# A change to a kernel

A Trainium2 kernel in raw Bass. Each change is traced through the code before it is run; then its result is given, and at the end why.

## The inputs

From the reference program:

~~~python
D_MODEL = 2048
BATCH = 1
SEQ = 256
DEPTH = 2
CHUNK = 64
N_LEFT_CHUNKS = 8
BAND = (N_LEFT_CHUNKS + 1) * CHUNK
A_HEADS = 16
A_HEAD_DIM = 64
A_WIDTH = A_HEADS * A_HEAD_DIM
MAX_REL = 128
N_REL = 2 * MAX_REL + 1
S5_WIDTH = D_MODEL // 2
S5_GROUP = 16
S5_GROUPS = S5_WIDTH // S5_GROUP
S5_STATE = 64
DT_MIN = 0.001
DT_MAX = 0.1
C_HEADS = 16
C_HEAD_DIM = 128
C_WIDTH = C_HEADS * C_HEAD_DIM
Q_BLOCK = 128
EVEN_MIX = A_WIDTH + S5_WIDTH
W_IN_EVEN = 3 * A_WIDTH + S5_WIDTH + A_WIDTH + S5_WIDTH
W_IN_ODD = 3 * C_WIDTH + C_WIDTH + C_HEADS
N_EVEN = (DEPTH + 1) // 2
N_ODD = DEPTH // 2
EPS = 1e-6
N_EVEN_2 = (DEPTH + 1) // 2
N_ODD_2 = DEPTH // 2
NORM_EPS = 1e-6
NEG_INF = -1e30
FORCE_SCORE = 1e30
TINY = 1e-30
D_A = D_MODEL
A_DK = 128
A_HEADS_2 = D_A // 128
A_DV = D_A // A_HEADS_2
A_QK = A_HEADS_2 * A_DK
A_CHUNK = 64
D_B = D_MODEL
B_HEADS = 16
B_DH = D_B // B_HEADS
B_KV = 4
B_HPG = B_HEADS // B_KV
B_KVW = B_KV * B_DH
CMP_LEN = 32
CMP_STRIDE = 16
SEL_LEN = 64
def setup_inputs(seed=0):
    out = dict(first_inputs(seed))
    for name, value in second_inputs(seed + 1).items():
        if name != "x":
            out[name + "_2"] = value
    return out
def setup_inputs(seed=0):
    import zlib
    import numpy as np
    out = dict(_drawn_inputs(seed))
    spreads = {}
    factors = {'norm_even_g': 3.808,
     's5_lambda_re': 64.0,
     's5_lambda_im': 33.88,
     's5_log_dt': 34.128,
     's5_b_re': 47.48,
     's5_b_im': 48.336,
     's5_c_re': 47.368,
     's5_c_im': 48.808,
     'w_glu': 3.265,
     'b_glu': 33.26,
     'norm_odd_g': 8.0}
    for name, (base, spread) in spreads.items():
        noise = np.random.default_rng([zlib.crc32(name.encode()), seed]).standard_normal(out[name].shape)
        drawn = base * np.exp(spread * noise) if base else spread * noise
        out[name] = __import__('jax').numpy.asarray(drawn.astype(out[name].dtype))
    for name, factor in factors.items():
        out[name] = (out[name] * factor).astype(out[name].dtype)
    return out
~~~

## The kernel

This version passes the check below. Parts that the changes do not touch are left out, as marked.

~~~python
from contextlib import ExitStack
import math
import numpy as np
import concourse.bass as bass
from concourse import mybir
F32 = mybir.dt.float32
U32 = mybir.dt.uint32
ALU = mybir.AluOpType
ACT = mybir.ActivationFunctionType
AX_X = mybir.AxisListType.X
P = 128
T = 256
D = 2048
KT = D // P
HALF = P
RING = 7
SLOTS = 10
TILES = 16
SLOT = TILES * P
HALF_SLOT = SLOT // 2
CREDIT = 12
PAIRS = 8
HEADS = 16
GROUPS = 4
HPG = 4
NCMP = 15
CMP_LEN, CMP_STRIDE = 32, 16
RGB = 10
CHUNK = 64
# ... lines 30 to 46 left out
def columns(spec):
    out, at = {}, 0
# ... lines 49 to 52 left out
PARAMS, N_PARAMS = columns([
# ... lines 54 to 57 left out
RG_COLS = dict(w=0, b=4, ba=5, bi=6, lam=7)
CONSTS, N_CONSTS = columns([
# ... lines 60 to 77 left out
class Load:
    def __init__(self, slot, src, width, freed, others=0):
        self.slot, self.src, self.width, self.freed, self.others = slot, src, width, freed, others
class Phase:
    def __init__(self, turns, units, loads, scratch=()):
        self.turns, self.units, self.loads, self.scratch = turns, units, loads, scratch
class Fast:
    def __init__(self, ph, pairs, kh, first):
        self.ph, self.pairs, self.kh, self.first = ph, pairs, kh, first
def plan(phases):
    units = 0
    landed = [0] * SLOTS
    last = [0] * SLOTS
    for ph in phases:
        ph.base = units
        per = [0] * SLOTS
        for ld in ph.loads:
            per[ld.slot] += 16 * (1 + ld.others)
        so_far = [0] * SLOTS
        prev = {}
        for ld in ph.loads:
            so_far[ld.slot] += 16 * (1 + ld.others)
            ld.land0 = landed[ld.slot] + so_far[ld.slot]
            ld.land_per = per[ld.slot]
            ld.free0 = ph.base + prev[ld.slot] if ld.slot in prev else last[ld.slot]
            final = [x for x in ph.loads if x.slot == ld.slot][-1].freed
            ld.free_later = (0, prev[ld.slot]) if ld.slot in prev else (-1, final)
            prev[ld.slot] = ld.freed
        ph.scratch_free = {s: last[s] for s in ph.scratch}
        for s in range(SLOTS):
            landed[s] += per[s] * ph.turns
            if s in prev:
                last[s] = ph.base + (ph.turns - 1) * ph.units + prev[s]
        units += ph.units * ph.turns
        for s in ph.scratch:
            last[s] = units
    return phases
def program(nc, a, out):
    with ExitStack() as ctx:
# ... lines 117 to 123 left out
        psum = ctx.enter_context(nc.psum_tensor("psum", [P, 8, 512], F32))
        bank = [psum[:, n, :] for n in range(8)]
# ... lines 126 to 128 left out
        mix = sb("mix", [P, 32, T])
# ... lines 130 to 160 left out
        w2 = sb("w2", [P, 2, T])
# ... lines 162 to 170 left out
        def tiles(name, n):
            return lambda i: a[name][ds(i, 1), n].rearrange("a p n -> (a p) n")
        even1 = Phase(PAIRS, 6, [Load(n, tiles("w_even1", n), SLOT, n + 1) for n in range(4)] +
                      [Load(6, None, 0, 6, 2)] +
                      [Load(n, tiles("w_even1", n), SLOT, n + 1) for n in range(4, 6)])
        glu = Phase(1, 8, [Load(n, tiles("w_glu", n), SLOT, 2 * n + 2) for n in range(4)])
        def four(name, slots):
            return [Load(slots[n], tiles(name, n), SLOT, (6, 7, 13, 14)[n]) for n in range(4)]
        pairs4 = ((0, 1, None), (2, 3, None))
        out1 = Phase(4, 14, four("w_out1", (4, 0, 1, 2)), (5, 6))
        forget = Phase(1, 1, [Load(7, tiles("w_forget", 0), KT * HEADS, 1)])
        odd1 = Phase(HEADS, 4, [Load((3, 4, 0, 1)[n], tiles("w_odd1", n), SLOT, n + 1) for n in range(4)])
        out2 = Phase(4, 14, four("w_out2", (2, 5, 3, 4)), (6, 7, 0))
# ... lines 184 to 191 stand in the diff
        rg = Phase(RGB, 5, [Load((0, 3, 1, 2)[n], tiles("w_rg", n), SLOT, (1, 2, 3, 5)[n]) for n in range(4)] +
                   [Load(7, tiles("w_rgg", 0), 8 * P, 4)])
# ... lines 194 to 200 stand in the diff
        mix_flat = mix[:, :, :].rearrange("p k t -> p (k t)")
        wides = [w[:, :, :].rearrange("p k t -> p (k t)") for w in (wide_a, wide_b, wide_c)]
        h_flat = h[:, :, :].rearrange("p k t -> p (k t)")
        ring_flat = ring[:, :, :].rearrange("p s n -> p (s n)")
        def at(slot, c0, c1):
            if slot < RING:
                return ring[:, slot, c0:c1]
            if slot == 7:
                return ring[:, 6, HALF_SLOT + c0:HALF_SLOT + c1]
            return mix_flat[:, (20, 24)[slot - 8] * T + c0:(20, 24)[slot - 8] * T + c1]
        def lower(slot):
            return at(slot, 0, HALF_SLOT)
        fast1.spare, fast1.spare_slots = [lower(5), at(5, HALF_SLOT, SLOT), lower(6)], (5, 5, 6)
        fast2.spare, fast2.spare_slots = [lower(6), lower(7), lower(0)], (6, 7, 0)
        fast3.spare, fast3.spare_slots = [lower(6), lower(7), lower(5)], (6, 7, 5)
        fast4.spare, fast4.spare_slots = [w[:, 2 * T:7 * T] for w in wides], ()
        def weights(f, q, part, j):
            n0, n1, more = f.pairs[q]
            if j < 8:
                c = ((part % 2) * 8 + j) * P
                return at(f.ph.loads[n1 if part // 2 else n0].slot, c, c + P)
            c = (part * (f.kh - 8) + j - 8) * P
            return at(f.ph.loads[more].slot, c, c + P)
        def pieces(f, q):
            n0, n1, more = f.pairs[q]
            lo, hi = (f.ph.loads[n].slot for n in (n0, n1))
# ... lines 227 to 240 left out
        sums4 = [sums_in(ring_flat[:, 4 * SLOT:4 * SLOT + 40 * P], 10)[:, f] for f in range(4)]
# ... lines 242 to 244 left out
        used = ctx.enter_context(nc.semaphore("used"))
# ... lines 246 to 250 left out
        def done(ph, i, unit):
            return ph.base + i * ph.units + unit
# ... lines 253 to 255 left out
        def tile(ph, n, t):
            return at(ph.loads[n].slot, t * P, (t + 1) * P)
# ... lines 258 to 265 left out
        sums_made, forms_made = signal("sums_made"), signal("forms_made")
        first_read, later_read = signal("first_read"), signal("later_read")
# ... lines 268 to 291 left out
        hq_tanh, hq_used, hv_ready, hg_tanh, hg_used = (signal(n) for n in (
# ... lines 293 to 297 left out
        ho_ready, ho_guess, ho_norm, ht_ready, h_mixed = (signal(n) for n in (
            "ho_ready", "ho_guess", "ho_norm", "ht_ready", "h_mixed"))
        gate_exp = signal("gate_exp")
        ckv_ready, cblk_ready, c_tanh, c_silu, c_out, c_kept = (signal(n) for n in (
            "ckv_ready", "cblk_ready", "c_tanh", "c_silu", "c_out", "c_kept"))
        nkv_ready, near_ready, cur_kv = signal("nkv_ready"), signal("near_ready"), signal("cur_kv")
        xb_ready, xc_ready, rg_pre, rg_r, rg_a, rg_v, rg_s, rgg_tanh, rgg_used, rg_mixed = (signal(n) for n in (
# ... lines 305 to 318 left out
        gates_sb = sb("gates_sb", [P, 2, 3 * HEADS])
# ... lines 320 to 335 left out
        def after(n):
            return n + CREDIT
# ... lines 338 to 345 left out
        def _(sp):
            def fill(ph, ld, i, first):
# ... lines 348 to 363 left out
                sp.dma_start(at(ld.slot, 0, ld.width), ld.src(i)).then_inc(landed[ld.slot], 16)
# ... lines 365 to 384 left out
        def _(pe):
            def product(ph, i, n, dst, k0=0, k1=KT, h_from=None):
                if k0 == 0:
                    wait_load(pe, ph, i, n)
                for k in range(k0, k1):
                    if h_from is not None:
                        pe.wait_ge(h_ready, after(h_from + k + 1))
                    mm = pe.matmul(dst[:, 0:T], tile(ph, n, k), h[:, k, :], start=k == 0, stop=k == KT - 1)
                if k1 == KT:
                    mm.then_inc(used, 1)
            def values(ph, i, n, dst):
                wait_load(pe, ph, i, n)
                for tt in range(2):
                    for k in range(KT):
                        mm = pe.matmul(dst[:, tt * P:(tt + 1) * P], h[:, k, tt * P:(tt + 1) * P], tile(ph, n, k),
                                       start=k == 0, stop=k == KT - 1)
# ... lines 401 to 404 left out
            def norm_of_squares(n):
                for k in range(KT):
                    if k % 4 == 0:
                        pe.wait_ge(squares, after(4 * n + k // 4 + 1))
                    mm = pe.matmul(bank[7][:, 0:T], ones, mix[:, k, :], start=k == 0, stop=k == KT - 1)
                mm.then_inc(sum_ready, 1)
            def block_products(f, i, q, lo, hi, sums, sums_needed, late=None, banks_free=()):
                ph, kh = f.ph, f.kh
# ... lines 413 to 440 stand in the diff
                pe.wait_ge(first_read, after(2 * g + 1))
                run(first, lambda j: weights(f, q, 1, j), lambda j: mix[:, hi[j], early], False)
                pe.wait_ge(forms_made, after(2 * g + 2))
                pe.wait_ge(later_read, after(5 * g + 2))
                run(second, form(2), lambda j: mix[:, hi[j], later], False)
                pe.wait_ge(sums_made, after(sums_needed))
# ... lines 447 to 456 stand in the diff
                                   start=True, stop=True)
                return mm
            def turn_probs(dst, src):
# ... lines 460 to 464 left out
            def pair(i, last):
# ... lines 466 to 488 left out
                wait_load(pe, even1, i, 4)
# ... lines 490 to 535 left out
            for b in range(8):
                pe.wait_ge(glu_t, after(b - 1))
                if b % 2 == 0:
                    wait_load(pe, glu, 0, b // 2)
# ... lines 540 to 549 left out
            wait_load(pe, forget, 0, 0)
            for k in range(KT):
                pe.wait_ge(h_ready, after(KT + k + 1))
# ... lines 553 to 583 left out
            def head(i, last):
# ... lines 585 to 605 left out
                product(hgrn, i, 3, bank[1], 4, 7)
# ... lines 607 to 609 left out
                pe.wait_ge(h_mixed, after(i))
                pe.matmul(bank[4][:, 0:P], wide_b[:, 7, 0:P], wide_b[:, 7, P:T], start=True, stop=True)\
                    .then_inc(att_far, 1)
                product(hgrn, i, 3, bank[1], 7, 9)
                pe.wait_ge(lv_used, after(8 * i + 8))
                pe.wait_ge(att_ready, after(i + 1))
                pe.wait_ge(hv_ready, after(i + 1))
                pe.matmul(bank[5][:, 0:P], small[:, 0:P], vN[:, 0:P], start=True, stop=True)
# ... lines 618 to 625 stand in the diff
                    mm = pe.transpose(bank[4][:, tt * P:(tt + 1) * P], w6[:, 0, 0, tt * P:(tt + 1) * P], ident)
                mm.then_inc(ht_ready, 1)
            product(hgrn, 0, 0, bank[0], h_from=3 * KT)
            with pe.Fori(0, HEADS - 1) as i:
# ... lines 630 to 658 stand in the diff
            pe.wait_ge(c_silu, after(2))
# ... lines 660 to 668 stand in the diff
                def finish(e, half):
                    n = 4 * i + e
                    if half == 0:
                        pe.wait_ge(p_ready, after(s_base + n + 1))
                        turn_probs(bank[4], prob[:, 0, :])
                        turn_probs(bank[7], prob[:, 1, :])
                        for tt in range(2):
                            mm = pe.transpose(bank[6][0:NCMP, T + tt * P:T + (tt + 1) * P], prob_c[:, tt, :], ident)
# ... lines 677 to 693 left out
                for e in range(HPG):
# ... lines 695 to 709 left out
                    for tt in range(2):
                        mm = pe.matmul(bank[6][:, tt * NCMP:(tt + 1) * NCMP], qT[:, tt * P:(tt + 1) * P],
                                       kc_cur[:, 0:NCMP], start=True, stop=True)
                    mm.then_inc(s_ready, 1)
                    product(nsa, i, 5 + 2 * e, bank[1], 4, KT)
                finish(HPG - 1, 0)
                if not last:
# ... lines 717 to 723 stand in the diff
            out_proj(fast3, 4, 0, range(8), range(8, 16), sums3a, 20, None, ((o_used, after(o_base + HEADS)),))
            out_proj(fast3, 4, 4, range(16, 24), range(24, 32), sums3b, 24)
            norm(2)
            with pe.Fori(0, RGB) as i:
                pe.wait_ge(xb_ready, after(2 * i))
                product(rg, i, 0, bank[0][:, 0:T], h_from=4 * KT)
                product(rg, i, 1, bank[1][:, 0:T])
                pe.wait_ge(rgg_used, after(i))
                product(rg, i, 2, bank[4][:, 0:T])
                pe.wait_ge(xc_ready, after(2 * i + 2))
                wait_load(pe, rg, i, 4)
                pe.wait_ge(rg_pre, after(i))
                for g in range(2):
                    for e in range(2):
                        for c in range(2):
                            mm = pe.matmul(bank[2 + g][:, e * T:(e + 1) * T], tile(rg, 4, 4 * g + 2 * e + c),
                                           w2[:, c, :], start=c == 0, stop=c == 1)
# ... lines 741 to 747 stand in the diff
            st = Steps(s, step_sem["act"])
            def norm(n):
                st.mark(s.activation(unused[:, :], ccol("eps"), ACT.Ln))
                st.settle()
                s.wait_ge(sum_ready, after(n + 1))
                st.mark(s.activation(rstd[:, :], bank[7][:, 0:T], ACT.Ln, bias=ccol("eps"), scale=1.0 / D))
                st.settle()
                s.activation(rstd[:, :], rstd[:, :], ACT.Exp, scale=-0.5).then_inc(rms_guess, 1)
            def block_reads(f, turns, first, squares):
                with s.Fori(0, turns) as n:
                    i = first + n
                    for q in range(2):
                        g = f.first + 2 * i + q
                        s.wait_ge(used, done(f.ph, i, 7 * q + 1))
                        s.wait_ge(later_read, after(5 * g - 1))
                        s.activation(kept, bank[3 * q][:, 0:P], ACT.Copy).then_inc(first_read, 1)
                        s.wait_ge(used, done(f.ph, i, 7 * q + 5))
# ... lines 765 to 775 left out
            s.activation(s5t[:, 0, :], pcol("log_dt"), ACT.Exp).then_inc(s5_act, 1)
            s.wait_ge(s5_mid, after(1))
            s.activation(s5[:, 0, 0:32], s5t[:, 1, :], ACT.Exp).then_inc(s5_act, 1)
            s.wait_ge(sp_in, after(1))
            st.mark(s.activation(rgt[:, 1, :], rgt[:, 0, :], ACT.Exp, scale=-1.0))
            s.activation(lbt[:, 1, :], lbt[:, 0, :], ACT.Exp).then_inc(sp_exp, 1)
# ... lines 782 to 784 left out
            for c in range(4):
                s.wait_ge(x_in[c], 16)
                s.activation(mix[:, 4 * c:4 * c + 4, :], x[:, 4 * c:4 * c + 4, :], ACT.Square).then_inc(squares, 1)
            s.wait_ge(con_in, 16)
            norm(0)
            turns = wide_a[:, :, :].rearrange("p (t c) n -> p t c n", c=2)
            trig = wide_c[:, :, :].rearrange("p (t c) n -> p t c n", c=2)
            with s.Fori(0, PAIRS) as i:
                s.wait_ge(used, done(even1, i, 1))
                s.wait_ge(y_used, after(i))
                s.activation(uT[:, :], bank[0][:, 0:T], ACT.Copy).then_inc(u_ready, 1)
                s.wait_ge(used, done(even1, i, 2))
                s.activation(qT[:, :], bank[1][:, 0:T], ACT.Copy, scale=64 ** -0.5).then_inc(q_ready, 1)
# ... lines 798 to 804 left out
                s.wait_ge(used, done(even1, i, 3))
                s.activation(kT[:, :], bank[0][:, 0:T], ACT.Copy).then_inc(k_ready, 1)
                s.wait_ge(used, done(even1, i, 4))
# ... lines 808 to 812 left out
                s.wait_ge(used, done(even1, i, 5))
                s.activation(gate[:, :], bank[0][:, 0:T], ACT.Tanh, scale=0.5).then_inc(za_tanh, 1)
# ... lines 815 to 817 left out
                s.wait_ge(used, done(even1, i, 6))
                s.activation(sq[:, 0, :], bank[1][:, 0:T], ACT.Tanh, scale=0.5).then_inc(zb_tanh, 1)
                s.wait_ge(gelu_in, after(i + 1))
                s.activation(sq[:, 1, :], w4[:, 1, :], ACT.Tanh, scale=GELU_S).then_inc(gelu_t, 1)
            for b in range(8):
                s.wait_ge(used, done(glu, 0, b + 1))
# ... lines 824 to 832 left out
            with s.Fori(0, HEADS) as i:
                s.wait_ge(used, done(odd1, i, 1))
                s.activation(qT[:, :], bank[0][:, 0:T], ACT.Copy, scale=P ** -0.5).then_inc(q_ready, 1)
                s.wait_ge(used, done(odd1, i, 2))
                s.activation(kT[:, :], bank[1][:, 0:T], ACT.Copy).then_inc(k_ready, 1)
                s.wait_ge(used, done(odd1, i, 3))
# ... lines 839 to 844 left out
                s.wait_ge(used, done(odd1, i, 4))
                s.activation(gate[:, :], bank[1][:, 0:T], ACT.Tanh, scale=0.5).then_inc(z_tanh, 1)
            block_reads(fast2, 4, 0, True)
            norm(2)
            for c in range(4):
                s.wait_ge(h_ready, after(2 * KT + 4 * c + 4))
                s.activation(mix[:, 4 * c:4 * c + 4, :], x[:, 4 * c:4 * c + 4, :], ACT.Square).then_inc(squares, 1)
            norm(3)
            with s.Fori(0, HEADS) as i:
                st.enter(i, 4)
                s.wait_ge(hf_in, after(i + 1))
                s.activation(w2[:, 1, :], w2[:, 0, :], ACT.Exp, scale=-1.0).then_inc(hf_exp, 1)
                s.wait_ge(hf_split, after(i + 1))
                st.mark(s.activation(w8[:, 0, :], w4[:, 0, :], ACT.Ln))
                s.activation(w8[:, 1, :], w4[:, 1, :], ACT.Ln, scale=1.0 / SPLIT).then_inc(hf_ln, 1)
                s.wait_ge(used, done(hgrn, i, 2))
                s.activation(gate[:, :], bank[1][:, 0:T], ACT.Tanh, scale=0.5).then_inc(hq_tanh, 1)
                s.wait_ge(span_low, after(i + 1))
                s.activation(wide_b[:, 0:4, :], wide_a[:, 0:4, :], ACT.Exp).then_inc(decay_low, 1)
                s.wait_ge(span_ready, after(12 * i + 12))
                s.activation(wide_b[:, 4:8, :], wide_a[:, 4:8, :], ACT.Exp).then_inc(decay_ready, 1)
                s.wait_ge(used, done(hgrn, i, 3))
                s.activation(vN[:, :], bank[0][:, 0:T], ACT.Copy).then_inc(hv_ready, 1)
# ... lines 868 to 870 left out
                for tt in range(2):
                    st.mark(s.activation(w6[:, 1, 0, tt * P:(tt + 1) * P], bank[5][:, tt * P:(tt + 1) * P], ACT.Square,
                                         accum_out=stat[:, 0, tt, 0:1]))
                st.settle()
                st.mark(s.activation(stat[:, 1, :, 0], stat[:, 0, :, 0], ACT.Ln, bias=ccol("eps"), scale=1.0 / P))
                st.settle()
                s.activation(stat[:, 2, :, 0], stat[:, 1, :, 0], ACT.Exp, scale=-0.5).then_inc(ho_guess, 1)
                s.wait_ge(used, done(hgrn, i, 4))
# ... lines 879 to 898 stand in the diff
            with s.Fori(0, GROUPS) as i:
                for n, (dst, b) in enumerate(((kT, 0), (vN, 1), (kT2, 0), (vN2, 1))):
                    s.wait_ge(used, done(nsa, i, n + 1))
                    s.activation(dst[:, :], bank[b][:, 0:T], ACT.Copy).then_inc(nkv_ready, 1)
                def keep_turned(e):
                    s.wait_ge(pt_ready, after(s_base + 4 * i + e + 1))
                    s.activation(probT_c[0:NCMP, :], bank[6][0:NCMP, T:2 * T], ACT.Copy)
                    s.activation(probT[:, 0, :], bank[4][:, 0:384], ACT.Copy).then_inc(pt_used, 1)
                    s.activation(probT[:, 1, :], bank[7][:, 0:384], ACT.Copy).then_inc(pt_used, 1)
                for e in range(HPG):
                    s.wait_ge(used, done(nsa, i, 5 + 2 * e))
                    s.activation(qT[:, :], bank[0][:, 0:T], ACT.Copy, scale=P ** -0.5).then_inc(q_ready, 1)
# ... lines 911 to 920 left out
                    s.wait_ge(used, done(nsa, i, 6 + 2 * e))
                    s.activation(gate[:, :], bank[1][:, 0:T], ACT.Tanh, scale=0.5).then_inc(z_tanh, 1)
# ... lines 923 to 926 left out
            with s.Fori(0, RGB) as i:
                for c in range(2):
                    s.wait_ge(used, done(rg, i, c + 1))
                    s.wait_ge(xc_ready, after(2 * i))
                    s.activation(xpad[:, c, 4:T + 4], bank[c][:, 0:T], ACT.Copy).then_inc(xb_ready, 1)
                s.wait_ge(used, done(rg, i, 4))
# ... lines 933 to 938 left out
                ins.then_inc(rg_pre, 1)
                s.wait_ge(rg_r, after(i + 1))
                for func, dst in ((ACT.Exp, w8), (ACT.Tanh, w9)):
                    for c in range(2):
                        ins = s.activation(dst[:, c, :], w5[:, c, :], func,
                                           scale=cur[:, 8 * c + RG_COLS["lam"]:8 * c + RG_COLS["lam"] + 1])
                ins.then_inc(rg_a, 1)
                s.wait_ge(rg_v, after(i + 1))
                s.activation(w6[:, 0, :, :], w3[:, :, :], ACT.Sqrt, scale=0.25).then_inc(rg_s, 1)
                s.wait_ge(used, done(rg, i, 5))
# ... lines 949 to 953 left out
        def _(g):
# ... lines 955 to 964 left out
            with g.Fori(0, HEADS) as i:
# ... lines 966 to 973 left out
                last = bv[:, :, 0, CHUNK - 1:CHUNK].to_broadcast([P, 2, CHUNK])
                g.tensor_tensor(dv[:, :, 0, :], last, bv[:, :, 0, :], ALU.subtract).then_inc(span_ready, 1)
# ... lines 976 to 995 left out
            g.wait_ge(c_kept, after(2))
            g.wait_ge(ho_ready, after(HEADS))
            o_base, s_base = PAIRS + HEADS, 2 * PAIRS + HEADS
            with g.Fori(0, GROUPS) as i:
# ... lines 1000 to 1003 left out
                g.tensor_copy(kc_cur[:, 0:NCMP], Kc[:, ds(NCMP * i, NCMP)]).then_inc(cur_kv, 1)
# ... lines 1005 to 1016 left out
        def _(v):
            st = Steps(v, step_sem["dve"])
            def then(instruction):
                st.mark(instruction)
                st.settle()
# ... lines 1022 to 1031 left out
            def sums(dst, lo, hi, before, only=range(4)):
                at_ = lambda x, n: x[:, :, n * P:(n + 1) * P]
                for n in only:
                    if n == 0:
                        ins = v.tensor_tensor(dst[0], at_(lo, 1), at_(hi, 1), ALU.add)
                    elif n == 1:
                        v.wait_ge(sums_made, after(before + 1))
# ... lines 1039 to 1041 left out
                    else:
                        v.wait_ge(sums_made, after(before + 2))
                        ins = v.tensor_tensor(dst[3], at_(hi, 0), dst[1], ALU.subtract)
                    ins.then_inc(sums_made, 1)
            def three_forms(f, i, q, first=False):
                for n in f.pairs[q]:
                    if n is not None:
                        v.wait_ge(landed[f.ph.loads[n].slot], f.ph.loads[n].land0 + i * f.ph.loads[n].land_per)
                if not first:
                    v.wait_ge(used, done(f.ph, i, 7 * q - 4))
                else:
                    for s in f.spare_slots[0:2]:
                        v.wait_ge(used, f.ph.scratch_free[s])
                for (b11, b21, b12, b22), (t2, t1, t4) in pieces(f, q):
                    st.mark(v.tensor_tensor(t1, b12, b11, ALU.subtract))
                    st.mark(v.tensor_tensor(b12, b12, b22, ALU.subtract))
                st.settle()
                for n, ((b11, b21, b12, b22), (t2, t1, t4)) in enumerate(pieces(f, q)):
                    ins = v.tensor_tensor(t2, b22, t1, ALU.subtract)
                    if n == len(pieces(f, q)) - 1:
                        ins.then_inc(forms_made, 1)
                    else:
                        st.mark(ins)
            def fourth_form(f, i, q, first=False):
                g = f.first + 2 * i + q
                v.wait_ge(forms_made, after(2 * g + 1))
                if len(pieces(f, q)) > 1:
                    st.settle()
                if not first:
                    v.wait_ge(used, done(f.ph, i, 7 * q - 1))
                else:
                    for s in f.spare_slots[2:]:
                        v.wait_ge(used, f.ph.scratch_free[s])
                for n, ((b11, b21, b12, b22), (t2, t1, t4)) in enumerate(pieces(f, q)):
                    ins = v.tensor_tensor(t4, b21, t2, ALU.subtract)
                    if n == len(pieces(f, q)) - 1:
                        ins.then_inc(forms_made, 1)
                    else:
                        st.mark(ins)
            def combine(f, i, q, more, block, squares, between=None):
                g = f.first + 2 * i + q
                second, third = (bank[3 * q + n][:, 0:P] for n in (1, 2))
                v.wait_ge(used, done(f.ph, i, 7 * q + 2))
                v.wait_ge(first_read, after(2 * g + 1))
                v.tensor_tensor(part_b, second, kept, ALU.add).then_inc(later_read, 1)
                v.wait_ge(used, done(f.ph, i, 7 * q + 4))
                v.tensor_tensor(part_c, second, kept, ALU.add).then_inc(later_read, 1)
                v.wait_ge(later_read, after(5 * g + 2))
                v.tensor_tensor(block_pair[:, 1, P:T], third, part_c, ALU.add).then_inc(later_read, 1)
                if more:
                    three_forms(f, i + q, 1 - q)
                v.wait_ge(used, done(f.ph, i, 7 * q + 6))
                v.tensor_tensor(block_pair[:, 0, P:T], second, kept, ALU.add).then_inc(later_read, 1)
                v.wait_ge(used, done(f.ph, i, 7 * q + 7))
                v.tensor_tensor(block_pair[:, 1, 0:P], third, part_b, ALU.add).then_inc(later_read, 1)
# ... lines 1097 to 1203 left out
            with v.Fori(0, PAIRS) as i:
# ... lines 1205 to 1207 left out
                v.wait_ge(landed[6], even1.loads[4].land0 + i * even1.loads[4].land_per)
# ... lines 1209 to 1278 left out
            for b in range(8):
# ... lines 1280 to 1286 left out
                if b % 4 == 3:
                    v.wait_ge(used, glu.base)
# ... lines 1289 to 1292 left out
            v.wait_ge(used, done(forget, 0, 1))
# ... lines 1294 to 1300 left out
            def forget_head(i):
# ... lines 1302 to 1310 left out
                v.reciprocal(pinv[:, 0, :], psums[:, 0, :]).then_inc(f_cum, 1)
# ... lines 1312 to 1334 left out
            with v.Fori(0, HEADS) as i:
                kk, qs = w9[:, 0, :], w9[:, 1, :]
                st.enter(i, 27)
                v.wait_ge(used, done(hgrn, i, 1))
                v.tensor_scalar(w2[:, 0, :], bank[0][:, 0:T], -80.0, None, ALU.max).then_inc(hf_in, 1)
                v.wait_ge(h_mixed, after(i))
# ... lines 1341 to 1390 left out
                for tt in range(2):
                    ins = v.tensor_scalar(w6[:, 0, 0, tt * P:(tt + 1) * P], bank[5][:, tt * P:(tt + 1) * P],
                                          stat[:, 3, tt, 0:1], None, ALU.mult)
                ins.then_inc(ho_norm, 1)
                v.wait_ge(hg_tanh, after(i + 1))
                v.scalar_tensor_tensor(gz[:, :], gate[:, :], 1.0, bank[1][:, 0:T], ALU.add, ALU.mult)\
                    .then_inc(hg_used, 1)
                v.wait_ge(hg_used, after(i + 1))
                v.wait_ge(ht_ready, after(i + 1))
# ... lines 1400 to 1408 stand in the diff
                windows = bass.AP(base.tensor, base.offset, [base.ap[0], [1, CMP_LEN], [T, GROUPS],
                                                             [CMP_STRIDE, NCMP]])
                blocks = dst[:, :, :].rearrange("p k t -> p (k t)")[:, 0:CMP_LEN * GROUPS * NCMP]\
                    .rearrange("p (l g n) -> p l g n", l=CMP_LEN, g=GROUPS)
# ... lines 1413 to 1418 stand in the diff
                                            ALU.mult))
                v.tensor_scalar(w2[:, n, 0:60], w4[:, n, 0:60], 0.5, None, ALU.mult).then_inc(c_silu, 1)
            s_base, g_base, o_base = 2 * PAIRS + HEADS, HEADS, PAIRS + HEADS
            v.wait_ge(used, nsa.base)
            sums(sums3a, mix[:, 0:8, :], mix[:, 8:16, :], 16)
            def nsa_group(i, last):
                st.mark(v.tensor_copy(gcur[:, :, :], gates_sb[:, :, ds(3 * HPG * i, 3 * HPG)]))
                for e in range(HPG):
                    n = 4 * i + e
                    if last and e == HPG - 1:
                        three_forms(fast3, 0, 0, True)
# ... lines 1430 to 1462 left out
            def late_sums(q):
                if q == 0:
                    v.wait_ge(used, out3.base)
# ... lines 1466 to 1471 left out
            def rg_block(i, last):
                v.wait_ge(rg_mixed, after(i))
                then(v.tensor_copy(cur[:, 0:16], pcol("rg")[:, ds(16 * i, 16)]))
                for c in range(2):
                    v.wait_ge(xb_ready, after(2 * i + c + 1))
                    f = 8 * c
                    then(v.tensor_scalar(w2[:, c, :], xpad[:, c, 4:T + 4], cur[:, f + 3:f + 4],
                                         cur[:, f + RG_COLS["b"]:f + RG_COLS["b"] + 1], ALU.mult, ALU.add))
                    for j in (2, 1, 0):
                        ins = v.scalar_tensor_tensor(w2[:, c, :], xpad[:, c, j + 1:j + 1 + T], cur[:, f + j:f + j + 1],
                                                     w2[:, c, :], ALU.mult, ALU.add)
                        if j:
# ... lines 1484 to 1489 stand in the diff
                v.wait_ge(xc_ready, after(2 * i + 2))
                st.mark(v.scalar_tensor_tensor(w4[:, :, :], w4[:, :, :], 1.0, w2[:, :, :], ALU.add, ALU.mult))
                v.wait_ge(rg_a, after(i + 1))
                v.wait_ge(rg_r, after(i + 1))
                then(v.tensor_tensor(w3[:, :, :], w8[:, :, :], w8[:, :, :], ALU.mult))
                then(v.scalar_tensor_tensor(w3[:, :, :], w3[:, :, :], 1.0, w9[:, :, :], ALU.add, ALU.mult))
                v.tensor_scalar(w3[:, :, :], w3[:, :, :], -1.0, 0.0, ALU.mult, ALU.max).then_inc(rg_v, 1)
                v.wait_ge(rg_s, after(i + 1))
# ... lines 1498 to 1506 stand in the diff
                    .then_inc(rgg_used, 1)
                st.settle()
                v.wait_ge(rgg_used, after(i + 1))
                v.scalar_tensor_tensor(mix[:, ds(2 * i, 2), :], wide_b[:, 0:2, :], 0.5, wide_c[:, 0:2, :], ALU.mult,
                                       ALU.mult).then_inc(rg_mixed, 1)
                v.wait_ge(rg_mixed, after(i + 1))
                sums([m[:, ds(i, 1), :] for m in sums4], mix[:, ds(2 * i, 1), :], mix[:, ds(2 * i + 1, 1), :], 24 + 4 * i)
            with v.Fori(0, RGB - 1) as i:
                st.enter(i, 14)
                rg_block(i, False)
                st.leave(RGB - 1)
            rg_block(RGB - 1, True)
# ... lines 1519 to 1523 left out
def shape_constants():
    c = np.zeros((P, N_CONSTS), np.float32)
    def put(name, value):
        at, width = CONSTS[name]
# ... lines 1528 to 1536 left out
    last = CMP_STRIDE * np.arange(NCMP)[None, :] + CMP_LEN - 1
# ... lines 1538 to 1552 left out
def lay_out(i):
    def col(v, width):
        return np.reshape(v, (width, P)).T
    def cut(w, first, width=P):
# ... lines 1557 to 1566 left out
    def put(name, value):
        at, width = PARAMS[name]
# ... lines 1569 to 1605 left out
    we, wo, w2 = i["w_in_even"][0], i["w_in_odd"][0], i["even_w_in_2"][0]
    out = dict(
# ... lines 1608 to 1619 left out
        w_cmp1=np.stack([i[f"cmp_w1_{c}_2"][0].reshape(2, TILES, P, P)[half].transpose(1, 0, 2).reshape(P, -1)
                         for c in "kv" for half in range(2)])[None],
        w_cmp2=np.concatenate([i["cmp_w2_k_2"][0], i["cmp_w2_v_2"][0]], 1)[None, None],
# ... lines 1623 to 1644 left out
~~~

## The check

Each version is built for the chip and then run in the instruction-level simulator with its race detector on. The run must end, and the outputs must be finite and agree with the reference within bounds. A version can fail by a data race, a semaphore race, a deadlock, NaN or inf, wrong values, a read of memory that it has not written, or a refusal by the build. The simulator fills memory that was never written with NaN and refuses most reads of bytes that still belong to an earlier tile.

## Change 1, to the kernel above

~~~diff
--- before.py
+++ after.py
@@ -184,8 +184,8 @@
         hgrn = Phase(HEADS, 4, [Load((1, 2, 5, 0)[n], tiles("w_hgrn", n), SLOT, n + 1) for n in range(4)])
         gates = Phase(1, 1, [Load(7, tiles("w_gates", 0), KT * 3 * HEADS, 1)])
         cmp_in = Phase(GROUPS, 2, [Load(3 + n, tiles("w_cmp_in", n), SLOT, n + 1) for n in range(2)])
-        cmp_w1 = Phase(1, 5, [Load((1, 2, 5, 0)[n], tiles("w_cmp1", n), SLOT, n + 1) for n in range(4)] +
-                       [Load(6, tiles("w_cmp2", 0), 2 * P, 5)])
+        cmp_w1 = Phase(1, 4, [Load((1, 2, 5, 0)[n], tiles("w_cmp1", n), SLOT, n + 1) for n in range(4)] +
+                       [Load(6, tiles("w_cmp2", 0), 2 * P, 4)])
         nsa = Phase(GROUPS, 12, [Load((3, 4, 1, 2, 5, 0)[n % 6], tiles("w_nsa", n), SLOT, n + 1)
                                  for n in range(12)])
         out3 = Phase(8, 14, four("w_out3", (3, 4, 1, 2)), (5, 6, 7, 8, 9))
@@ -194,7 +194,7 @@
         first, rest = four("w_out4", (0, 3, 1, 2)), [Load(8 + n, tiles("w_out4b", n), 8 * P, 7 * n + 7)
                                                      for n in range(2)]
         out4 = Phase(4, 14, [first[0], first[1], rest[0], first[2], first[3], rest[1]])
-        phases = plan([even1, glu, out1, forget, odd1, out2, hgrn, gates, cmp_in, cmp_w1, nsa, out3,
+        phases = plan([even1, glu, out1, forget, odd1, out2, hgrn, cmp_in, gates, cmp_w1, nsa, out3,
                        rg, out4])
         fast1, fast2 = Fast(out1, pairs4, 8, 0), Fast(out2, pairs4, 8, 8)
         fast3, fast4 = Fast(out3, pairs4, 8, 16), Fast(out4, ((0, 1, 2), (3, 4, 5)), 10, 32)
@@ -413,28 +413,34 @@
                 g = f.first + 2 * i + q
                 first, second, third = (bank[3 * q + n][:, 0:P] for n in range(3))
                 early, later = slice(0, P), slice(P, T)
-                def run(dst, stationary, moving, new, wait=None):
-                    for j in range(kh):
-                        if wait is not None and j == wait[0]:
-                            pe.wait_ge(wait[1], wait[2])
+                def run(dst, stationary, moving, new, k0=0, k1=kh):
+                    for j in range(k0, k1):
                         mm = pe.matmul(dst, stationary(j), moving(j), start=new and j == 0,
                                        stop=new and j == kh - 1, skip_group_check=not new)
-                    mm.then_inc(used, 1)
+                    if k1 == kh:
+                        mm.then_inc(used, 1)
                 def form(n):
                     return lambda j: f.spare[n][:, j * P:(j + 1) * P]
                 wait_load(pe, ph, i, f.pairs[q][0])
                 if f.pairs[q][2] is not None:
                     wait_load(pe, ph, i, f.pairs[q][2])
                 pe.wait_ge(first_read, after(2 * g - 2))
-                run(first, lambda j: weights(f, q, 0, j), lambda j: mix[:, lo[j], early], True, late)
+                upto = kh if late is None else late[0]
+                run(first, lambda j: weights(f, q, 0, j), lambda j: mix[:, lo[j], early], True, 0, upto)
                 for sem, value in banks_free:
                     pe.wait_ge(sem, value)
                 pe.wait_ge(forms_made, after(2 * g + 1))
-                pe.wait_ge(sums_made, after(sums_needed - 2))
+                pe.wait_ge(sums_made, after(sums_needed - 2 if late is None else late[3]))
                 pe.wait_ge(later_read, after(5 * g - 6))
-                run(second, form(0), lambda j: sums[1][:, j], True)
+                run(second, form(0), lambda j: sums[1][:, j], True, 0, upto)
                 pe.wait_ge(later_read, after(5 * g - 5))
-                run(third, form(1), lambda j: sums[0][:, j], True)
+                run(third, form(1), lambda j: sums[0][:, j], True, 0, upto)
+                if late is not None:
+                    pe.wait_ge(late[1], late[2])
+                    run(first, lambda j: weights(f, q, 0, j), lambda j: mix[:, lo[j], early], True, upto)
+                    pe.wait_ge(sums_made, after(sums_needed - 2))
+                    run(second, form(0), lambda j: sums[1][:, j], True, upto)
+                    run(third, form(1), lambda j: sums[0][:, j], True, upto)
                 pe.wait_ge(sums_made, after(sums_needed - 1))
                 pe.wait_ge(later_read, after(5 * g + 1))
                 run(second, lambda j: weights(f, q, 2, j), lambda j: sums[2][:, j], False)
@@ -447,10 +453,14 @@
                 pe.wait_ge(later_read, after(5 * g + 3))
                 run(third, lambda j: weights(f, q, 3, j), lambda j: sums[3][:, j], False)
             def out_proj(f, turns, first, lo, hi, sums, sums_needed, late=None, banks_free=()):
-                with pe.Fori(0, turns) as i:
+                start = 0 if late is None else 1
+                if late is not None:
                     for q in range(2):
-                        block_products(f, first + i, q, lo, hi, sums, sums_needed, None if q else late,
+                        block_products(f, first, q, lo, hi, sums, sums_needed, None if q else late,
                                        () if q else banks_free)
+                with pe.Fori(start, turns) as i:
+                    for q in range(2):
+                        block_products(f, first + i, q, lo, hi, sums, sums_needed, None, () if q else banks_free)
             def causal_scores(dst, keys, queries=qT):
                 for c0, width, q0 in ((0, P, 0), (P, T, P)):
                     mm = pe.matmul(dst[:, c0:c0 + width], queries[:, q0:q0 + P], keys[:, 0:width],
@@ -618,8 +628,10 @@
                 pe.matmul(bank[5][:, P:T], small[:, P:T], vN[:, P:T], start=True, stop=False)
                 pe.matmul(bank[5][:, P:T], near[:, 0:P], vN[:, 0:P], start=False, stop=True).then_inc(ho_ready, 1)
                 product(hgrn, i, 3, bank[1], 9, KT)
-                if not last:
-                    pe.wait_ge(hv_ready, after(i + 1))
+                pe.wait_ge(hv_ready, after(i + 1))
+                if last:
+                    product(cmp_in, 0, 0, bank[0])
+                else:
                     product(hgrn, i + 1, 0, bank[0])
                 pe.wait_ge(ho_norm, after(i + 1))
                 for tt in range(2):
@@ -630,29 +642,32 @@
                 head(i, False)
             head(HEADS - 1, True)
             pe.wait_ge(hg_used, after(HEADS))
-            pe.wait_ge(h_mixed, after(HEADS))
+            product(cmp_in, 0, 1, bank[1])
+            with pe.Fori(1, GROUPS) as i:
+                for n in range(2):
+                    pe.wait_ge(ckv_ready, after(2 * i + n - 1))
+                    product(cmp_in, i, n, bank[n])
             wait_load(pe, gates, 0, 0)
             for tt in range(2):
                 for k in range(KT):
-                    mm = pe.matmul(bank[6][:, tt * 48:(tt + 1) * 48], h[:, k, tt * P:(tt + 1) * P],
-                                   at(7, k * 48, (k + 1) * 48), start=k == 0, stop=k == KT - 1)
+                    mm = pe.matmul(bank[6][:, tt * P:(tt + 1) * P], h[:, k, tt * P:(tt + 1) * P],
+                                   at(7, k * 48, k * 48 + P), start=k == 0, stop=k == KT - 1)
             mm.then_inc(used, 1)
-            with pe.Fori(0, GROUPS) as i:
-                for n in range(2):
-                    pe.wait_ge(ckv_ready, after(2 * i + n - 1))
-                    product(cmp_in, i, n, bank[n])
             for n in range(2):
                 pe.wait_ge(cblk_ready, after(n + 1))
                 blk = (wide_a, wide_c)[n].rearrange("p k t -> p (k t)")
                 for l in range(CMP_LEN):
                     if l % TILES == 0:
                         wait_load(pe, cmp_w1, 0, 2 * n + l // TILES)
-                    mm = pe.matmul(bank[2 + n][:, 0:GROUPS * NCMP], tile(cmp_w1, 2 * n + l // TILES, l % TILES),
-                                   blk[:, l * GROUPS * NCMP:(l + 1) * GROUPS * NCMP], start=l == 0,
+                    mm = pe.matmul(bank[2 + n][:, 0:P], tile(cmp_w1, 2 * n + l // TILES, l % TILES),
+                                   blk[:, l * GROUPS * NCMP:l * GROUPS * NCMP + P], start=l == 0,
                                    stop=l == CMP_LEN - 1)
                     if l % TILES == TILES - 1:
                         mm.then_inc(used, 1)
+            pe.wait_ge(ckv_ready, after(2 * GROUPS))
+            product(nsa, 0, 0, bank[0])
             wait_load(pe, cmp_w1, 0, 4)
+            pe.wait_ge(h_mixed, after(HEADS))
             pe.wait_ge(c_silu, after(1))
             pe.matmul(bank[4][:, 0:GROUPS * NCMP], at(6, 0, P), w2[:, 0, 0:GROUPS * NCMP], start=True, stop=True)\
                 .then_inc(c_out, 1)
@@ -660,9 +675,7 @@
             for g in range(GROUPS):
                 mm = pe.matmul(bank[5][0:NCMP, g * P:(g + 1) * P], w2[:, 1, g * NCMP:(g + 1) * NCMP],
                                at(6, P, 2 * P), start=True, stop=True)
-            mm.then_inc(used, 1)
-            pe.wait_ge(c_kept, after(2))
-            pe.wait_ge(ckv_ready, after(2 * GROUPS))
+            mm.then_inc(c_out, 1)
             q_base, o_base, g_base = PAIRS + HEADS, PAIRS + HEADS, HEADS
             s_base = 2 * PAIRS + HEADS
             def group(i, last):
@@ -717,7 +730,6 @@
                     pe.wait_ge(q_ready, after(q_base + 4 * i + 4))
                     product(nsa, i + 1, 0, bank[0])
                 finish(HPG - 1, 1)
-            product(nsa, 0, 0, bank[0])
             with pe.Fori(0, GROUPS - 1) as i:
                 group(i, False)
             group(GROUPS - 1, True)
@@ -741,7 +753,7 @@
                 mm.then_inc(used, 1)
                 product(rg, i, 3, bank[5][:, 0:T])
             pe.wait_ge(rg_mixed, after(RGB - 1))
-            out_proj(fast4, 4, 0, range(0, 20, 2), range(1, 20, 2), sums4, 24 + 4 * RGB, (9, rg_mixed, after(RGB)))
+            out_proj(fast4, 4, 0, range(0, 20, 2), range(1, 20, 2), sums4, 24 + 4 * RGB, (9, rg_mixed, after(RGB), 20 + 4 * RGB))
             norm(3)
         @block.scalar
         def _(s):
@@ -879,20 +891,22 @@
                 s.wait_ge(hq_used, after(i + 1))
                 s.activation(gate[:, :], bank[1][:, 0:T], ACT.Tanh, scale=0.5).then_inc(hg_tanh, 1)
                 st.leave(HEADS)
-            s.wait_ge(used, done(gates, 0, 1))
-            s.activation(w2[:, 0, 0:96], bank[6][:, 0:96], ACT.Exp, scale=-1.0).then_inc(gate_exp, 1)
             with s.Fori(0, GROUPS) as i:
                 for n in range(2):
                     s.wait_ge(used, done(cmp_in, i, n + 1))
                     s.activation(wide_b[:, ds(i + 4 * n, 1), :].rearrange("p a t -> p (a t)"), bank[n][:, 0:T],
                                  ACT.Copy).then_inc(ckv_ready, 1)
+            s.wait_ge(used, done(gates, 0, 1))
+            s.activation(w2[:, 0, 0:96].rearrange("p (a n) -> p a n", a=2),
+                         bank[6][:, 0:T].rearrange("p (a n) -> p a n", a=2)[:, :, 0:48], ACT.Exp, scale=-1.0)\
+                .then_inc(gate_exp, 1)
             for n in range(2):
                 s.wait_ge(used, done(cmp_w1, 0, 2 * n + 2))
                 s.activation(w3[:, n, 0:GROUPS * NCMP], bank[2 + n][:, 0:GROUPS * NCMP], ACT.Tanh, scale=0.5)\
                     .then_inc(c_tanh, 1)
             s.wait_ge(c_out, after(1))
             s.activation(Kc[:, :], bank[4][:, 0:GROUPS * NCMP], ACT.Copy).then_inc(c_kept, 1)
-            s.wait_ge(used, done(cmp_w1, 0, 5))
+            s.wait_ge(c_out, after(2))
             s.activation(Vc[0:NCMP, :, :], bank[5][0:NCMP, :].rearrange("p (g d) -> p g d", g=GROUPS), ACT.Copy)\
                 .then_inc(c_kept, 1)
             s_base = 2 * PAIRS + HEADS
@@ -1400,9 +1414,6 @@
                 v.scalar_tensor_tensor(mix[:, ds(i, 1), :].rearrange("p a t -> p (a t)"), bank[4][:, 0:T],
                                        cur[:, 3:4], gz[:, :], ALU.mult, ALU.mult).then_inc(h_mixed, 1)
                 st.leave(HEADS)
-            v.wait_ge(gate_exp, after(1))
-            then(v.tensor_scalar(w2[:, 0, 0:96], w2[:, 0, 0:96], 1.0, None, ALU.add))
-            then(v.reciprocal(gates_sb[:, :, :].rearrange("p a n -> p (a n)"), w2[:, 0, 0:96]))
             v.wait_ge(ckv_ready, after(2 * GROUPS))
             for n, (dst, pe_name) in enumerate(((wide_a, "pe_k"), (wide_c, "pe_v"))):
                 base = wide_b[:, 4 * n, 0:1]
@@ -1413,6 +1424,9 @@
                 v.tensor_tensor(blocks, windows,
                                 pcol(pe_name).unsqueeze(2).unsqueeze(3).to_broadcast([P, CMP_LEN, GROUPS, NCMP]),
                                 ALU.add).then_inc(cblk_ready, 1)
+            v.wait_ge(gate_exp, after(1))
+            then(v.tensor_scalar(w2[:, 0, 0:96], w2[:, 0, 0:96], 1.0, None, ALU.add))
+            then(v.reciprocal(gates_sb[:, :, :].rearrange("p a n -> p (a n)"), w2[:, 0, 0:96]))
             for n in range(2):
                 v.wait_ge(c_tanh, after(n + 1))
                 then(v.scalar_tensor_tensor(w4[:, n, 0:60], w3[:, n, 0:60], 1.0, bank[2 + n][:, 0:60], ALU.add,
@@ -1484,6 +1498,9 @@
                             then(ins)
                         else:
                             ins.then_inc(xc_ready, 1)
+                if last:
+                    three_forms(fast4, 0, 0, True)
+                    fourth_form(fast4, 0, 0, True)
                 v.wait_ge(rg_pre, after(i + 1))
                 then(v.tensor_scalar(w3[:, :, :], w3[:, :, :], 1.0, None, ALU.add))
                 v.reciprocal(w5[:, :, :], w3[:, :, :]).then_inc(rg_r, 1)
@@ -1498,9 +1515,6 @@
                 then(v.tensor_tensor(w4[:, :, :], w4[:, :, :], w6[:, 0, :, :], ALU.mult))
                 for c in range(2):
                     st.mark(v.tensor_tensor_scan(wide_b[:, c, :], w8[:, c, :], w4[:, c, :], 0.0, ALU.mult, ALU.add))
-                if last:
-                    three_forms(fast4, 0, 0, True)
-                    fourth_form(fast4, 0, 0, True)
                 v.wait_ge(rgg_tanh, after(i + 1))
                 v.scalar_tensor_tensor(wide_c[:, 0:2, :], wide_a[:, 0:2, :], 1.0,
                                        psum[:, 4:6, 0:T], ALU.add, ALU.mult)\
~~~

### Trace

1. The diff in order.
 - Plan: `cmp_w1` drops from 5 units to 4 and its slot 6 load is freed at 4; `gates` moves after `cmp_in`.
 - `block_products`: `run` takes k0 and k1. With `late`, all three accumulations (banks 3q, 3q+1, 3q+2) run to `late[0]`, wait, then finish. `out_proj` peels turn 0 when `late` is given.
 - `head`: the `hv_ready` wait becomes unconditional, and the last head issues `product(cmp_in, 0, 0, bank[0])`.
 - PE middle: `cmp_in` precedes `gates`; `gates` and `cmp_w1` products widen to 128 columns; `product(nsa, 0, 0)` moves up; the `h_mixed` wait moves down; the `c_kept` wait goes; the last small matmul signals `c_out`.
 - `late` gains `20 + 4 * RGB`.
 - Scalar: the gate Exp moves and reads bank 6 strided; `c_out` 2 replaces unit 5.
 - Vector: the gate reciprocal moves after `cblk_ready`; the fast4 forms of the last rg block move ahead of `v.wait_ge(rg_pre, after(i + 1))`.

2. Counts of `used`. hgrn's 64 units end at `cmp_in.base`. The last head's new product is unit 1 and `product(cmp_in, 0, 1, bank[1])` unit 2. The loop from 1 to 3 gives 3 to 8, gates 1, `cmp_w1` 4, then `product(nsa, 0, 0)` is nsa unit 1. PE order matches the plan list, so every `done(...)` names the intended instruction.

3. Does the early `cmp_in` overwrite bank 0 or 1? Bank 0 last held the hgrn values, copied by `s.activation(vN...).then_inc(hv_ready, 1)`; PE waits `hv_ready` 16 first. Bank 1 is covered by `hg_used` 16. In the loop, i=1, n=0 waits `ckv_ready` 1 and n=1 waits 2; i=3, n=1 waits 6. Each count is the previous copy of that bank. Closed.

4. Can the loads deadlock? `cmp_in` uses slots 3 and 4, last used by out2; `gates` uses slot 7, free at the end of out2. Neither waits for a unit that comes after its own use, whichever way the left-out sync lines order these two.

5. The scalar copies into `wide_b` can now precede `h_mixed` 16. PE's read of `wide_b[:, 7, ...]` is earlier in PE order, and the scalar engine has passed its last-head work on bank 5, which follows `ho_ready`. The printed Vector work after that touches `gz`, bank 4 and `mix`. Some hgrn lines that consume `wide_b` are left out; no printed read conflicts.

6. Widened gates: k=15 reads slot 7 columns 720 to 848, while the load is 768 wide. `lower(7)` was written over 1024 columns by the out2 forms, so 768 to 848 is stale but finite. Output columns depend only on their own rhs column, and the Exp keeps `[:, :, 0:48]`, so the excess is discarded. Two sequential groups in bank 6 are safe: by the Trainium skill's PSUM page the first matmul clears bits, not data.

7. Widened `cmp_w1`: l=31 reads 1860 to 1988 of a 2048-element row. The tail past 1920 is stale. `wide_a[:, 4:8, :]` was read whole by an Exp before. The last write of `wide_c`'s tail is in left-out lines. Only output columns 60 and above can see it, and readers take 0:60.

8. Slot 6 is freed at unit 4, yet `at(6, P, 2 * P)` is read afterwards. Is it overwritten? No later load names slot 6; `fast3.spare` uses `lower(6)`, written in nsa's last group after earlier heads' scores, which PE issues after these matmuls. Closed. `c_out` is raised twice by PE alone, and the waits for 1 then 2 are ordered. Bank 4 is guarded by the moved `h_mixed` wait. Banks 4 and 5 are next used inside `group`, part of which is left out; the scalar's K and V copies (`nkv_ready`) follow its Kc and Vc copies in queue order.

9. Vector reorder of the gates: Exp writes `w2[:, 0, 0:96]`, `gate_exp` 1 is awaited, both operations settle, and only then does `c_silu` rewrite `w2`. Closed.

10. The moved forms in rg block 9. `three_forms(fast4, 0, 0, True)` waits for the landed loads 0, 1, 2 (slots 0, 3, 8). Slots 0 and 3 free at units 1 and 2 of turn 9, which need nothing later from Vector, so no deadlock. The spares are `w[:, 2 * T:7 * T]`, and rg touches only `0:2` of the wides. The scans' marks are now settled by the later `st.settle()` before the final multiply. Closed.

11. `late` is `(9, rg_mixed, after(10), 60)`. `sums` of block 8 starts at 24+32=56 and ends at 60, so sums for j=0..8 exist. Tail j=9 waits `rg_mixed` 10 and `sums_made` 62, which is block 9's first two sums. Mix tiles 0 to 16 are ready by `rg_mixed` 9. SBUF inputs close.

12. What about the destinations of those early parts? With q=0 they are banks 0, 1, 2. Banks 0 and 1 were copied to `xpad` under `xb_ready` 20, which precedes `xc_ready` 20, awaited by PE in rg turn 9. Bank 2 holds rg's gate pre-activations: `mm = pe.matmul(bank[2 + g]...`. In turn 9 the scalar engine waits `used, done(rg, i, 4)` and its work ends in `ins.then_inc(rg_pre, 1)`, count 10. The activation lines are left out, but Vector works from `w3` after `rg_pre`, and PE's own `pe.wait_ge(rg_pre, after(i))` before rewriting banks 2 and 3 marks that count as their release.

13. Is there a PE wait reaching `rg_pre` 10 before `run(third, form(1), ..., True, 0, upto)`? In rg turn 9 PE waits `rg_pre` 9. After the loop it waits `rg_mixed` 9, then the load, `first_read` 62, `forms_made` 65, `sums_made` 60, `later_read` 154 and 155. The read counts date from fast3; 60 is block 8. `forms_made` 65 is raised by `three_forms`, which now stands before Vector's `v.wait_ge(rg_pre, after(i + 1))`. The landed waits inside it depend on PE's `used`, not on the scalar engine.

14. Before the change, `run(first, ..., late)` waited `rg_mixed` 10 at j=9, before the second and third runs, and the forms came after `rg_pre` 10. Both edges are gone from the early third run: `pe.wait_ge(late[1], late[2])` now comes after it. So the matmul with start into bank 2 columns 0:128 is unordered with the scalar read of the same bank and quadrants. The Trainium skill's PSUM page says such pairs raise a collision and must be guarded by bank and quadrant; the PE work in between gives time, not order.

15. Weighing: the rest closes or rests on stale columns that are discarded. The bank 2 write is unordered on every schedule, by semaphore structure. Timing may keep the values right, but a race detector should report a data race between PE and the scalar engine in rg's last block.

Verdict before the run: it fails with a data race (chance of passing: 6 in 100).

### Result

The version failed with a data race.

~~~text
PsumBankConflict: PSUM bank conflict (core 0): PE WRITE(psum) and the earlier Activation READ(psum) both use PSUM bank 2, partitions 0-31, and nothing orders them: the earlier instruction is Activation instruction #884 and engine PE is only synchronized with Activation instructions through #882.
Prior Instruction I-4740 : ACT Activation out=[dt.float32@w3_set+256:[[512, 128], [1, 256]]] in=[dt.float32@psum_set+1280:[[4096, 128], [1, 256]], dt.float32@cur_set+13:[[32, 128], [1, 1]], -1, 0] func=ActivationFunctionType.Exp 
Current Instruction I-3700 :  PE Matmult wait:S[later_read]>=167 out=[dt.float32@psum_set+1024:[[4096, 128], [1, 128]]] in=[dt.float32@ring_set+8192:[[14336, 128], [1, 128]], dt.float32@wide_b_set+512:[[2048, 128], [1, 128]]] start_tensor_calc=True stop_tensor_calc=False tile_size=(128, 128) tile_position=(0, 0) 
~~~

## Trying a fix

Step 14 found this fault. The blocked write waits `later_read` 167, which is 155 plus `CREDIT`, so it is the early third run at `g` 32. Activation #884 is a gate Exp reading bank 2; PE is ordered only through #882. The run needs `rg_pre` 10 first, through `banks_free`.

~~~diff
--- before.py
+++ after.py
@@ -754,5 +754,6 @@
                 product(rg, i, 3, bank[5][:, 0:T])
             pe.wait_ge(rg_mixed, after(RGB - 1))
-            out_proj(fast4, 4, 0, range(0, 20, 2), range(1, 20, 2), sums4, 24 + 4 * RGB, (9, rg_mixed, after(RGB), 20 + 4 * RGB))
+            out_proj(fast4, 4, 0, range(0, 20, 2), range(1, 20, 2), sums4, 24 + 4 * RGB, (9, rg_mixed, after(RGB), 20 + 4 * RGB),
+                     ((rg_pre, after(RGB)),))
             norm(3)
         @block.scalar
~~~

The wait stands after the early bank 0 run and before banks 1 and 2 are written. Its count, 10, is raised after rg unit 4 of turn 9, which PE has already issued, so no cycle arises. Later turns repeat a wait already met. Banks 3 to 5 follow `rg_mixed` 10. The remaining risk is a fault hidden later in the fast4 phase or in left-out lines. Chance of passing: 88 in 100.

The patched version passed the check.

The run confirms that waiting for `rg_pre` 10 removes the conflict; the patched version was not run on a chip. The patch cures the fault: the missing edge now exists. It orders a little more than needed, since the early bank 1 run also waits and gives up its overlap with the gate reads. The early bank 0 run keeps its place. Banks 3 to 5 follow `rg_mixed` 10, so they need no such wait. That `rg_pre` 10 comes after the last gate read of bank 2 rests on left-out activation lines; the passed check bears it out.

## Why change 1 failed

Two engines that touch one PSUM bank in the same quadrants need an order even when their columns are disjoint; the Trainium skill's PSUM page gives this rule. On a chip an overlap would raise a collision and corrupt the read; whether the two would overlap in time was not measured. Before the change, `rg_mixed` 10, at j = 9 of the first run, stood ahead of the bank 2 write. So did `forms_made` 65, which Vector then raised only after `rg_pre` 10; either edge alone would have kept the order.

The trace in hindsight. The verdict was right. Steps 12 to 14 decided it, and they hold. Step 12 inferred the reader across left-out activation lines; the message bears it out. Steps 5, 7, 8 and 10 also leaned partly on left-out lines. The patched version keeps the widened reads, the early `cmp_in` product and the moved gates, so the check accepted those together.

To carry over. When an accumulation is split so that part of it runs before an old wait, check for every PSUM bank it opens early that some wait still orders it after the last access by another engine to the same bank and quadrants, even at disjoint columns.
